# A change to a kernel

A Trainium2 kernel in raw Bass. Each change is traced through the code before it is run; then its result is given, and at the end why.

## The inputs

From the reference program:

~~~python
D_MODEL = 1024
BATCH = 1
SEQ = 256
DEPTH = 2
CHUNK = 64
N_MIXERS = 2
N_A_LAYERS = (DEPTH + 1) // 2
N_B_LAYERS = DEPTH // 2
EPS = 1e-6
RET_HEADS = 4
RET_QK_DIM = D_MODEL // RET_HEADS
RET_V_DIM = 2 * RET_QK_DIM
RET_V_WIDTH = RET_HEADS * RET_V_DIM
RET_IN_WIDTH = 2 * D_MODEL + 2 * RET_V_WIDTH
ROPE_BASE = 10000.0
SGU_BLOCK = 128
SGU_GROUPS = 8
SGU_FFN = 6 * D_MODEL
SGU_HALF = SGU_FFN // 2
SGU_GROUP_DIM = SGU_HALF // SGU_GROUPS
PEER_HEADS = 8
PEER_NKEYS = 128
PEER_EXPERTS = PEER_NKEYS * PEER_NKEYS
PEER_KEY_DIM = 256
PEER_HALF = PEER_KEY_DIM // 2
PEER_TOPK = 16
PEER_TOKEN_BLOCK = 128
DEPTH_2 = 1
MEM_LEN = 256
ATT_WIDTH = D_MODEL // 2
HEAD_DIM = 64
N_ATT_HEADS = ATT_WIDTH // HEAD_DIM
CONV_WIDTH = D_MODEL - ATT_WIDTH
CONV_K = 3
DILATED_PATTERNS = ((128, 1), (512, 4), (2048, 16))
N_MEM_HEADS = 4
MEM_HEAD_DIM = D_MODEL // N_MEM_HEADS
D_FF = 4 * D_MODEL
NORM_EPS = 1e-6
NEG_INF = -1e30
IN_COLS = 3 * ATT_WIDTH + 3 * CONV_WIDTH
def setup_inputs(seed=0):
    out = dict(first_inputs(seed))
    for name, value in second_inputs(seed + 1).items():
        if name != "x":
            out[name + "_2"] = value
    return out
def setup_inputs(seed=0):
    import zlib
    import numpy as np
    out = dict(_drawn_inputs(seed))
    spreads = {}
    factors = {'sgu_b_in': 4.619,
     'sgu_ln_g': 4.043,
     'sgu_ln_b': 7.774,
     'g_mix_2': 3.757,
     'g_attn_out_2': 8.0,
     'g_conv_out_2': 8.0,
     'g_xattn_2': 8.0,
     'g_mem_2': 8.0,
     'g_mlp_2': 4.993,
     'g_final_2': 2.736}
    for name, (base, spread) in spreads.items():
        noise = np.random.default_rng([zlib.crc32(name.encode()), seed]).standard_normal(out[name].shape)
        drawn = base * np.exp(spread * noise) if base else spread * noise
        out[name] = __import__('jax').numpy.asarray(drawn.astype(out[name].dtype))
    for name, factor in factors.items():
        out[name] = (out[name] * factor).astype(out[name].dtype)
    return out
~~~

## The kernel

This version passes the check below. Parts that the changes do not touch are left out, as marked.

~~~python
import collections
from contextlib import ExitStack
import numpy as np
import concourse.bass as bass
from concourse import mybir
F32 = mybir.dt.float32
F32R = mybir.dt.float32r
BF16 = mybir.dt.bfloat16
I32 = mybir.dt.int32
U32 = mybir.dt.uint32
ALU = mybir.AluOpType
ACT = mybir.ActivationFunctionType
AX_X = mybir.AxisListType.X
P = 128
D = 1024
S = 256
TT = S // P
KD = D // P
# ... lines 19 to 21 left out
RET_QK = D // RET_HEADS
# ... lines 23 to 83 left out
    at, before, held = [], [], {}
# ... lines 85 to 96 left out
MODS = [(0, 1), (0, 0), (1, 0), (1, 1), (0, 2), (0, 3), (0, 4), (0, 5), (1, 2), (1, 3), (1, 4), (1, 5)]
MOD = {name: v for v, name in enumerate(MODS)}
STAGED = (6 * [[("arena", 20480), ("arena", 21504), ("mod", 4), ("mod", 5)]])[2:] + 2 * [[("arena", 20480), ("arena", 21504), ("arena", 17920), ("arena", 18944)]] \
    + 2 * [[("arena", 24576), ("mod", 4), ("mod", 5)]] + [[("arena", 24576), ("mod", 5)], [("arena", 21504), ("arena", 22528), ("arena", 23552)]]
SUMMED = [0, 1, 2, 3, 4, 5, 3, 3, 4, 5]
def ada_places():
    place, before, held = [], [], {}
    for v, allowed in enumerate(STAGED):
        free = sorted(allowed, key=lambda a: held.get(a, -1))
        for k in range(KD):
            place.append(free[k % len(free)])
            before.append(held.get(place[-1]))
            held[place[-1]] = v * KD + k
    return place, before
RET_ADAS = [(0, 0)] + 3 * [(1, 1)] + 6 * [(2, 2)] + [(2, 2), (2, 1)]
# ... lines 112 to 117 stand in the diff
    out = [("ret_in", c) for c in range(11)] + [("ret_y", 0), ("ret_y", 1), ("ret_in", 11), ("ret_y", 2), ("ret_y", 3)] + [("ret_out", c) for c in range(2)]
    out += [("query", 0, c) for c in range(4)] + [("peer", 0, t) for t in range(TT)]
    out += [("sgu_v", c) for c in range(6)] + [("sgu_u", c) for c in range(6)] + [("sgu_out", c) for c in range(2)]
# ... lines 121 to 126 left out
def small_in_order():
    def turned(n):
        return [("hT", n, t, g) for t, g in (sorted(ALL, key=lambda p: p[1]) if n in BY_HALVES else ALL)]
    def mods(*vs):
        return [("mod", v, half) for v in vs for half in range(2)]
# ... lines 132 to 149 left out
def two_blocks(nc, w, out):
    MATS = matrices(w)
    blocks, first_block_of = [], {}
    for name, ap, kt, ns in MATS:
        inner = len(ns) if name == ("w_out",) else 1
        for n in ns:
            first_block_of[name + (n,)] = len(blocks) + (n if inner > 1 else ns.index(n) * (kt // BK))
        places = [(n, kb) for n in ns for kb in k_order(name, kt)]
        for n, kb in sorted(places, key=lambda place: place[1]) if inner > 1 else places:
            blocks.append(ap[n, kb].rearrange("p (k n) -> p k n", k=BK))
    SUM = sums_in_order()
    SMALL = small_in_order()
# ... lines 162 to 192 left out
    with ExitStack() as ctx:
        def sb(name, shape, dt=F32):
            return ctx.enter_context(nc.sbuf_tensor(name, shape, dt))
        def sem(name):
            return ctx.enter_context(nc.semaphore(name))
        mod_base = (nc.sbuf_base + 31) // 32 * 32
        mod = sb("mod", [P, 2, 3, D])
        ring_base = (nc.sbuf_base + 31) // 32 * 32
        ring = sb("ring", [P, R, BK, BN])
        arena_base = (nc.sbuf_base + 31) // 32 * 32
        ARENA = 25600
        arena = sb("arena", [P, ARENA])
# ... lines 205 to 216 stand in the diff
        ms = sb("ms", [P, TT])
        eps = sb("eps", [P, 2])
        root = sb("root", [P, TT])
        rstd = sb("rstd", [P, TT])
        hp = [sb("head_even", [P, 8]), sb("head_odd", [P, 8])]
        hs = hp[0]
        col = sb("col", [P, 89])
        first_cols = sb("first_cols", [P, 2, KD])
        def at(name, offset, *shape, dt=F32):
            assert offset + int(np.prod(shape)) <= ARENA, name
            return nc.alloc_sbuf_tensor_at(name, [P, *shape], dt, offset=arena_base + 4 * offset)[:]
        hT_high, hT_low = at("hT_high", 0, KD, S, dt=F32R), at("hT_low", 2048, KD, S, dt=F32R)
# ... lines 229 to 234 stand in the diff
        r_ygT = (at("r_yg_high", 4096, 16, S, dt=F32R), at("r_yg_low", 8192, 16, S, dt=F32R))
        r_v, r_h, r_g = at("r_v", 8192, TT, 2048), at("r_h", 4096, TT, D), at("r_g", 12288, TT, 2048)
# ... lines 237 to 240 left out
        early_raw = [at("early_scores", 6144, BK, BN), nc.alloc_sbuf_tensor_at("early_mod", [P, BK, BN], F32, offset=mod_base + 12288)[:]]
        early_low = [at("early_scores_low", 6144, BK, BN, dt=F32R), nc.alloc_sbuf_tensor_at("early_mod_low", [P, BK, BN], F32R, offset=mod_base + 12288)[:]]
# ... lines 243 to 246 left out
        high_rows = [nc.alloc_sbuf_tensor_at(f"uv_high{i}", [P, 2, D], F32, offset=high_base + 8192 * (2 + i))[:] for i in range(2)]
        uv_rows = arena_rows + high_rows + [spare[:]]
        p_h = nc.alloc_sbuf_tensor_at("p_h", [P, TT, D], F32, offset=gain_base)[:]
# ... lines 250 to 265 left out
        s_stats = nc.alloc_sbuf_tensor_at("s_stats", [P, TT, 6, 6], F32, offset=junk_base)[:]
        s_mean = nc.alloc_sbuf_tensor_at("s_mean", [P, TT, 2], F32, offset=junk_base + 4 * 72)[:]
        m_h = nc.alloc_sbuf_tensor_at("m_h", [P, TT, D], F32, offset=mod_base)[:]
        m_kT = nc.alloc_sbuf_tensor_at("m_kT", [P, KD, S], F32, offset=mod_base + 8192)[:]
        m_v = nc.alloc_sbuf_tensor_at("m_v", [P, TT, D], F32, offset=mod_base)[:]
        m_row_gain = nc.alloc_sbuf_tensor_at("m_row_gain", [P, D], F32, offset=mod_base + 8192)[:]
# ... lines 272 to 284 left out
        part, ss_last = ms, hp[1][:, 0:TT]
        final_gain, mix_gain, x_gain, f_gain, out_gain = gain[:, 0, :], mod[:, 1, 1, :], gain[:, 1, :], gain[:, 0, :], gain[:, 1, :]
# ... lines 287 to 294 left out
        small_ready = sem("small_ready")
# ... lines 296 to 302 left out
        c_ready, ones_ready = sem("c_ready"), sem("ones_ready")
        x_ready, root_ready, h_ready = sem("x_ready"), sem("root_ready"), sem("h_ready")
        first_in = [sem(f"first_in{k}") for k in range(KD)]
# ... lines 306 to 311 stand in the diff
        scores_ready = sem("scores_ready")
        y_sq, y_ms, y_root, yg_ready = sem("y_sq"), sem("y_ms"), sem("y_root"), sem("yg_ready")
        keys_in = sem("keys_in")
# ... lines 315 to 336 left out
            def did(ins, signal=step, value=None):
                if signal is step:
                    count[0] += 1
                    value = count[0]
                ins.then_inc(signal, 1)
                pending[signal.name] = (signal, value)
# ... lines 343 to 357 left out
        def taken_small(name):
            i = SMALL[name]
# ... lines 360 to 362 left out
        def small_of(name):
            return small[SMALL[name] % 2]
# ... lines 365 to 375 left out
        def summed(v):
            return mod[:, SUMMED[v - 2] // 3, SUMMED[v - 2] % 3, :]
# ... lines 378 to 381 left out
        for after, count in zip((25, 25, 26, 27, 28, 29), RET_LATER):
# ... lines 383 to 394 left out
        def load_ada(eng, j):
            (l, part), k, old = MODS[2 + j // KD], j % KD, ADA_BEFORE[j]
            if old is not None:
                eng.wait_ge(ada_used, old + (1 if old % KD == KD - 1 else 2))
# ... lines 399 to 404 left out
            eng.dma_start(ada_rows[ADA_AT[j]], w["ada_w"][l, k * P:(k + 1) * P, part * D:(part + 1) * D]).then_inc(ada_landed[j][0], 16)
        def mod_of(v):
            l, part = MODS[v]
            return mod[:, part // 3, part % 3, :]
# ... lines 409 to 412 left out
        def half(g):
            return slice(g * 512, (g + 1) * 512)
        def wait_mod(eng, v):
            for half in range(2):
                eng.wait_ge(*taken_small(("mod", v, half)))
# ... lines 418 to 450 left out
        def _(pool):
            def load_gain(dst, row, signal):
                pool.dma_start(dst, bc(row.rearrange("(a d) -> a d", a=1), [P, D])).then_inc(signal, 16)
            def gathers(l):
                for s in range(TT * PICKS):
# ... lines 456 to 459 left out
                    if s == OPEN_AT:
                        pool.wait_ge(small_ready, SMALL[("scores", l, 3, TT - 1)] + 1)
# ... lines 462 to 500 left out
            def load_gain_and_bias(v):
                l, part = MODS[v]
# ... lines 503 to 507 left out
                if v > 2:
                    pool.wait_ge(ada_used, KD * (v - 3) + 1)
                if v == 8:
                    pool.wait_ge(bias_zero, 2)
                pool.dma_start(bias_row[0:1, :], w["ada_b"][l:l + 1, part * D:(part + 1) * D]).then_inc(bias_in, 16)
# ... lines 513 to 539 left out
        def _(pe):
# ... lines 541 to 543 left out
            def open_small(name):
                i = SMALL[name]
                if i >= 2:
                    pe.wait_ge(small_taken[i % 2], i // 2)
            def split(i):
                if i in low_by_pool:
                    pe.wait_ge(w_low_pool, low_by_pool.index(i) + 1)
                else:
                    pe.wait_ge(w_low, low_by_dve.index(i) + 1)
# ... lines 553 to 585 left out
            def columns_product(name, mat, n, rhs, kt=KD, before=None, parts=None, during=None, tiles=range(4)):
# ... lines 587 to 590 left out
                for kb in parts:
# ... lines 592 to 595 left out
                    for nt in tiles:
                        if during and kb == parts[0]:
                            during(nt)
                        for k in range(BK):
                            kk = kb * BK + k
                            n_tile = slice(nt * P, (nt + 1) * P)
# ... lines 602 to 607 left out
            def first_columns_product():
# ... lines 609 to 611 left out
                for kb in range(2):
                    i = first_block_of[name] + kb
                    high, low = ring_high[:, high_at[i]], raw_lows[raw_at[i]]
                    for term, (a, b) in enumerate(((high, hT[0]), (high, hT[1]), (low, hT[0]))):
# ... lines 616 to 619 left out
                        for k in range(BK):
# ... lines 621 to 623 left out
                            for nt in range(4):
                                n_tile = slice(nt * P, (nt + 1) * P)
                                mm = nc.tensor.matmul(acc[:, nt // 2, nt % 2 * S:(nt % 2 + 1) * S], a[:, k, n_tile], b[:, kk, :],
                                                      start=(kk == 0 and nt % 2 == 0 and term == 0), stop=(kk == KD - 1 and term == 2),
# ... lines 628 to 633 stand in the diff
                    name = ("mod", v, half)
                    open_small(name)
                    nc.tensor.matmul(small_of(name)[:, :], ones[:], rows[:, half * 512:(half + 1) * 512],
                                     start=True, stop=True).then_inc(small_ready, 1)
            def sum_first_columns(v):
                pe.wait_ge(first_used, KD + v)
                name = ("first_mod", v)
                open_small(name)
                for f in range(KD):
                    mm = nc.tensor.matmul(small_of(name)[:, f:f + 1], first_rows[KD - 1][:, 1 - v, f * P:(f + 1) * P], ones[:, 0:1],
                                          start=True, stop=True)
                mm.then_inc(small_ready, 1)
            def keep_running(name, count):
                open_small(name)
                for _ in range(count):
                    nc.tensor.matmul(small_of(name)[:, :].rearrange("p (a b) -> p a b", b=P), ident[:],
                                     ones[:].unsqueeze(1).broadcast_to([P, 4, P]), start=True, stop=True)
            def keep_warm(name, count):
                open_sum(name)
                for _ in range(count):
                    nc.tensor.matmul(sum_of(name)[:, 0, :].rearrange("p (a b) -> p a b", b=P), ident[:],
                                     ones[:].unsqueeze(1).broadcast_to([P, 4, P]), start=True, stop=True)
            def turn_group(n, h, t, g):
                pe.wait_ge(h_ready, h_count(n, t, g))
                name = ("hT", n, t, g)
                open_small(name)
                for k in range(4):
                    mm = nc.tensor.transpose(small_of(name)[:, k * P:(k + 1) * P],
                                             h[:, t, (4 * g + k) * P:(4 * g + k + 1) * P], ident[:])
                mm.then_inc(small_ready, 1)
# ... lines 664 to 693 left out
            def retention():
# ... lines 695 to 697 left out
                def attend(h):
# ... lines 699 to 702 left out
                    open_small(name)
                    sc = small_of(name)
                    for jt in range(TT):
                        o = sc[:, 0:S] if jt == 0 else sc[:, S:S + P]
                        for half in range(2):
                            mm = nc.tensor.matmul(o, r_kT[:, 2 * h + half, jt * P:(jt + 1) * P],
                                                  r_qT[:, 2 * h + half, jt * P:S], start=(half == 0), stop=(half == 1))
                    mm.then_inc(small_ready, 1)
# ... lines 711 to 721 left out
                def turn_head(h):
                    pe.wait_ge(yg_ready, h + 1)
                    for b in (2 * h, 2 * h + 1):
                        name = ("ygT", b)
                        open_small(name)
                        for q in range(4):
                            t, f = q % 2, 2 * b + q // 2
                            mm = nc.tensor.transpose(small_of(name)[:, q * P:(q + 1) * P], r_g[:, t, f * P:(f + 1) * P], ident[:])
                        mm.then_inc(small_ready, 1)
                def in_last_chunk(kb):
                    if kb == 0:
                        sum_mod(4)
# ... lines 734 to 754 left out
            def peer(l):
# ... lines 756 to 797 left out
                def scores(c):
                    pe.wait_ge(keys_in, 16 * (l + 1))
                    pe.wait_ge(*taken_sum(("query", l, c)))
                    for t in range(TT):
# ... lines 802 to 806 left out
                        mm.then_inc(small_ready, 1)
# ... lines 808 to 825 left out
                for t in range(TT):
                    open_small(("scores", l, 0, t))
                    head_scores(small_of(("scores", l, 0, t)), t, (0, 1) if t else (1,)).then_inc(small_ready, 1)
                columns_product(("query", l, 1), ("query", l), 1, hT, parts=(0,), tiles=(1, 2, 3))
                columns_product(("query", l, 1), ("query", l), 1, hT, parts=(1,))
                def between(s):
                    if s in PIECES:
                        piece = PIECES.index(s) + 8
# ... lines 834 to 838 left out
                    if s == TAKE_AT[3] + 4:
                        sum_mod(7 + 4 * l)
                    if l == 0 and s in SUM_AT:
                        if SUM_AT[s] == 3:
                            pe.wait_ge(mod_gain_used, 1)
                        sum_mod(SUM_AT[s])
                    if l == 1 and s in MEM_AT:
                        turn_rows(6, m_h, (MEM_AT.index(s),))
# ... lines 847 to 850 left out
                    if s in TILE_AT:
                        if l == 1:
                            pe.wait_ge(kv_taken, 4)
                        step = TILE_AT.index(s)
# ... lines 855 to 861 left out
                for i in range(UNITS):
# ... lines 863 to 867 left out
                    for k in range(h * TOPK, (h + 1) * TOPK):
# ... lines 869 to 875 left out
                        for half in range(2):
                            mm = nc.tensor.matmul(acc[:, half, :], p_diag[:, n % DIAGS, :], v[:, half * 512:(half + 1) * 512],
                                                  start=(k == 0), stop=(k == PICKS - 1))
                            if s == TT * PICKS - 1 and half == 0:
# ... lines 880 to 884 left out
            def memory_block(c, kb):
# ... lines 886 to 892 left out
                for k in range(BK):
                    kk = kb * BK + k
                    if c < 2:
                        for nt in range(4):
                            n_tile = slice(nt * P, (nt + 1) * P)
# ... lines 898 to 907 left out
                mm.then_inc(kv_ready if kb == 1 else w_used, 1)
            def sgu():
                turn_rows(2, p_h, (1,))
# ... lines 911 to 920 stand in the diff
                def mix(b):
                    name = ("mixed", b)
                    open_small(name)
                    for q in range(2):
                        f = 2 * b + q
                        for t in range(TT):
                            mm = nc.tensor.matmul(small_of(name)[:, q * S + t * P:q * S + (t + 1) * P],
                                                  s_v[:, t, f * P:(f + 1) * P], s_wsT[:, f // (CU // GROUPS), :],
                                                  start=True, stop=True)
                    mm.then_inc(small_ready, 1)
# ... lines 931 to 938 left out
                rows_product(("sgu_out", 1), ("sgu_out",), 1, s_us, CU, lambda kb: sum_mod(10) if kb == 2 else None, apart=2)
            def softmax_turned(tag, h, blocks_of):
                name = (tag + "T", h)
                open_small(name)
                for q, src in enumerate(blocks_of):
                    mm = nc.tensor.transpose(small_of(name)[:, q * P:(q + 1) * P], src, ident[:])
                mm.then_inc(small_ready, 1)
            def hybrid():
# ... lines 947 to 962 left out
                def att_out(b):
# ... lines 964 to 966 left out
                    open_small(name)
                    for j in range(2):
                        h, pT = 2 * b + j, b_pT[b % 2][:, j, :]
                        o = [small_of(name)[:, (2 * t + j) * HD:(2 * t + j + 1) * HD] for t in range(TT)]
# ... lines 971 to 974 left out
                    mm.then_inc(small_ready, 1)
# ... lines 976 to 999 left out
                for t in range(TT):
                    pe.wait_ge(arow_ready, t + 1)
                    name = ("att_rows", t)
                    open_small(name)
                    for q in range(4):
                        mm = nc.tensor.transpose(small_of(name)[:, q * P:(q + 1) * P], b_att[:, t, q * P:(q + 1) * P], ident[:])
                    mm.then_inc(small_ready, 1)
# ... lines 1007 to 1010 left out
                for c in range(2):
# ... lines 1012 to 1015 left out
                    if c == 0:
                        pe.wait_ge(sq_ready, 1)
                        open_small(("conv_sq",))
                        for q in range(4):
                            mm = nc.tensor.matmul(small_of(("conv_sq",))[:, 0:S], ones[:], b_sq[:, q, :], start=(q == 0), stop=(q == 3))
                        mm.then_inc(small_ready, 1)
# ... lines 1022 to 1029 left out
            def memory():
# ... lines 1031 to 1042 left out
                def attend(h):
                    pe.wait_ge(*taken_small(("mattT", h)))
                    name = ("matto", h)
                    open_small(name)
                    for e in range(2):
                        for m in range(2):
                            mm = nc.tensor.matmul(small_of(name)[:, e * S:(e + 1) * S],
                                                  m_v[:, m, h * S + e * P:h * S + (e + 1) * P], n_pT[:, h % 2, m, :],
                                                  start=(m == 0), stop=(m == 1))
                    mm.then_inc(small_ready, 1)
# ... lines 1053 to 1080 left out
                rows_product(("o_mem", 1), ("o_mem",), 1, n_oT, KD, first_half)
            def mlp():
                for c in range(8):
# ... lines 1084 to 1090 stand in the diff
            sum_first_columns(0)
            sum_first_columns(1)
            retention()
# ... lines 1094 to 1100 left out
        def _(dve):
# ... lines 1102 to 1105 left out
            def lows(upto):
                while split_blocks[0] <= upto:
                    i = split_blocks[0]
                    if i not in low_by_pool:
                        dve.wait_ge(w_high, i + 1)
                        did(V.tensor_tensor(raw_lows[raw_at[i]], raws[raw_at[i]], ring_high[:, high_at[i]].bitcast(F32), ALU.subtract),
                            w_low, low_by_dve.index(i) + 1)
                    split_blocks[0] += 1
            lowered = [0]
            def low_of(dst, high, full, name=None, signal=(dve_step, None)):
                lowered[0] += 1
                dve.wait_ge(t_high, lowered[0])
                did(V.tensor_tensor(dst, full, high.bitcast(F32), ALU.subtract), *(taken_small(name) if name else signal))
            def lows_hT(n, groups=ALL):
                for t, g in groups:
                    name = ("hT", n, t, g)
                    place = (slice(None), slice(4 * g, 4 * g + 4), slice(t * P, (t + 1) * P))
                    low_of(hT_low[place], hT_high[place], small_of(name)[:, :].rearrange("p (k t) -> p k t", t=P), name)
            ada_done, scaled = [0], [0]
# ... lines 1125 to 1130 stand in the diff
                        dve.wait_ge(bias_in, 16 * (v - 1))
                    if j:
                        dve.wait_ge(ada_used, j)
                    if k == KD - 1 and v > 7:
                        dve.wait_ge(small_ready, SMALL[("mod", v - 1, 1)] + 1)
                    did(V.scalar_tensor_tensor(out=summed(v) if k == KD - 1 else rows, in0=rows, scalar=col[:, k:k + 1], in1=ada_rows[ADA_AT[j - 1]] if k else bias_row,
                                               op0=ALU.mult, op1=ALU.add), ada_used, j + 1)
# ... lines 1138 to 1149 left out
            def scale_row(v):
                scaled[0] += 1
                dve.wait_ge(mod_gain_in, 16 * scaled[0])
                for half in range(2):
                    name, part = ("mod", v, half), slice(half * 512, (half + 1) * 512)
                    dve.wait_ge(small_ready, SMALL[name] + 1)
                    did(V.scalar_tensor_tensor(out=mod_of(v)[:, part], in0=small_of(name)[:, :], scalar=1.0, in1=mod_gain[:, part],
# ... lines 1157 to 1159 left out
            def norm(n, src, dst, scale, shift=None, shift_mod=None, begun=False):
# ... lines 1161 to 1175 left out
                for t, g in ALL:
                    if n == 6:
                        ins = V.scalar_tensor_tensor(out=dst[:, t, half(g)], in0=src[:, t, half(g)], scalar=rstd[:, t:t + 1], in1=scale[:, half(g)],
                                                     op0=ALU.mult, op1=ALU.mult)
                    else:
                        ins = V.scalar_tensor_tensor(out=dst[:, t, half(g)], in0=dst[:, t, half(g)], scalar=rstd[:, t:t + 1], in1=shift[:, half(g)],
                                                     op0=ALU.mult, op1=ALU.add)
                    did(ins, h_ready, h_count(n, t, g))
            def finish_tile(n, t, h, shift):
# ... lines 1185 to 1187 left out
                for g in range(2):
                    did(V.scalar_tensor_tensor(out=h[:, t, half(g)], in0=h[:, t, half(g)], scalar=rstd[:, t:t + 1], in1=shift[:, half(g)],
# ... lines 1190 to 1213 left out
            def product_by_halves(n, name, g, scale):
                dve.wait_ge(sum_ready, SUM[name] + 1)
                for t in range(TT):
                    xc = x[:, t, half(g)]
# ... lines 1218 to 1221 left out
                    did(V.tensor_tensor(b_h[:, t, half(g)], xc, scale[:, half(g)], ALU.mult), h_ready, h_count(n, t, g))
# ... lines 1223 to 1237 left out
            def first_modulations():
# ... lines 1239 to 1260 left out
                for v in range(2):
                    name = ("first_mod", v)
                    dve.wait_ge(small_ready, SMALL[name] + 1)
# ... lines 1264 to 1314 left out
            def retention():
                def decayed(h):
                    name = ("ret_s", h)
                    dve.wait_ge(small_ready, SMALL[name] + 1)
# ... lines 1319 to 1597 left out
            def sgu():
# ... lines 1599 to 1636 left out
                for b in range(CU // 2):
                    name = ("mixed", b)
                    dve.wait_ge(small_ready, SMALL[name] + 1)
# ... lines 1640 to 1667 left out
            def hybrid():
                def att_max(b):
                    name, stat = ("att", b), b_stat[:, b % 2]
                    dve.wait_ge(sum_ready, SUM[name] + 1)
                    for t in range(TT):
                        part, keys = slice(t * P, t * P + (t + 1) * P), (t + 1) * P
# ... lines 1674 to 1685 left out
                def att_take(b):
                    name, split_heads = ("atto", b), dict(t=TT, j=2)
                    dve.wait_ge(small_ready, SMALL[name] + 1)
# ... lines 1689 to 1740 left out
                dve.wait_ge(small_ready, SMALL[name] + 1)
                did(V.tensor_scalar(b_rs, small_of(name)[:, 0:S], 1.0 / 512, EPS, ALU.mult, ALU.add), *taken_small(name))
# ... lines 1743 to 1760 left out
            def memory():
# ... lines 1762 to 1785 left out
                for h in range(0, MEM_HEADS, 2):
# ... lines 1787 to 1794 left out
                    for g in (h, h + 1):
                        name = ("matto", g)
                        low_of(n_oT[1][:, 2 * g:2 * g + 2, :].rearrange("p e t -> p (e t)"),
                               n_oT[0][:, 2 * g:2 * g + 2, :].rearrange("p e t -> p (e t)"), small_of(name)[:, :], name)
# ... lines 1799 to 1806 left out
            def mlp():
# ... lines 1808 to 1820 left out
                def add_scaled(c, t):
                    name, xc = ("down", c), x[:, t, half(c)]
# ... lines 1823 to 1832 left out
                for t in range(TT):
                    one = slice(t, t + 1)
# ... lines 1835 to 1839 left out
                    dve.wait_ge(root_ready, norm_count(9, t))
                    did(V.reciprocal(ss[:, one], root[:, one]))
                    settle()
                    did(V.tensor_scalar(f_out[:, t, :], f_out[:, t, :], ss[:, one], None, ALU.mult))
                    settle()
                    dve.sem_inc(out_ready, 1)
            did(V.memset(ones[:], 1.0), ones_ready, 1)
            did(V.memset(eps[:], EPS), ones_ready, 2)
            did(V.memset(bias_row, 0.0), bias_zero, 1)
            first_modulations()
            retention()
            peer(0)
            sgu()
# ... lines 1853 to 1857 left out
        def _(act):
# ... lines 1859 to 1861 left out
            def highs(upto):
                while split_blocks[0] <= upto:
# ... lines 1864 to 1867 left out
                    did(A.activation(ring_high[:, high_at[i]], raws[raw_at[i]], ACT.Copy), w_high, i + 1)
                    split_blocks[0] += 1
            raised = [0]
            def high_of(dst, full):
                raised[0] += 1
                did(A.activation(dst, full, ACT.Copy), t_high, raised[0])
# ... lines 1874 to 1886 left out
            def first_half_root(n):
# ... lines 1888 to 1891 left out
                did(A.activation(part[:], ss[:], ACT.Identity, scale=1.0 / D, bias=eps[:, 0:1]))
                settle()
            def last_half_root(n, t):
                one = slice(t, t + 1)
                act.wait_ge(x_ready, norm_count(n, t))
                square(x[:, t, 512:D], ss_last[:, one])
                did(A.activation(root[:, one], ss_last[:, one], ACT.Sqrt, scale=1.0 / D, bias=part[:, one]), root_ready, norm_count(n, t))
            def tile_root(n, t):
                one = slice(t, t + 1)
# ... lines 1901 to 1904 left out
            def last_tile_root(l):
                n, one = (5 if l else 2), slice(1, 2)
# ... lines 1907 to 1909 left out
                did(A.activation(part[:, one], ss[:, one], ACT.Identity, scale=1.0 / D, bias=eps[:, 0:1]))
# ... lines 1911 to 1913 left out
            def final_tile_square(t):
                one = slice(t, t + 1)
                act.wait_ge(final_rows, t + 1)
                did(A.activation(junk[:], b_h[:, t, :], ACT.Square, accum_out=ss_last[:, one]), final_sq, t + 1)
            def final_tile_root(t):
                one = slice(t, t + 1)
# ... lines 1920 to 1922 left out
            def take_hT(n, groups=ALL):
                for t, g in groups:
                    name = ("hT", n, t, g)
                    act.wait_ge(small_ready, SMALL[name] + 1)
                    high_of(hT_high[:, 4 * g:4 * g + 4, t * P:(t + 1) * P],
                            small_of(name)[:, :].rearrange("p (k t) -> p k t", t=P))
            def take_first_tile(n):
                for g in range(2):
                    name = ("hT", n, 0, g)
                    take_small(name, p_hT[:, 4 * g:4 * g + 4, :], small_of(name)[:, :].rearrange("p (k t) -> p k t", t=P))
            def take_small(name, dst, src):
                act.wait_ge(small_ready, SMALL[name] + 1)
                did(A.activation(dst, src, ACT.Copy), *taken_small(name))
            def take_sum(name, dst, func=ACT.Copy):
                act.wait_ge(sum_ready, SUM[name] + 1)
# ... lines 1938 to 1943 stand in the diff
                    take_small(name, mod_of(v)[:, half * 512:(half + 1) * 512], small_of(name)[:, :])
            def retention():
                for c in range(4):
# ... lines 1947 to 1955 left out
                def yg_high(h):
                    for b in (2 * h, 2 * h + 1):
                        act.wait_ge(small_ready, SMALL[("ygT", b)] + 1)
                        high_of(r_ygT[0][:, 2 * b:2 * b + 2, :].rearrange("p f t -> p (f t)"), small_of(("ygT", b))[:, :])
# ... lines 1960 to 1973 left out
                for c in range(4):
                    if c == 3:
                        root_table()
                        head_root(0)
                        head_root(1)
# ... lines 1979 to 1985 stand in the diff
                head_root(3)
                yg_high(1)
                highs(first + 2)
# ... lines 1989 to 1994 stand in the diff
                first_half_root(1)
                load_keys(0)
                last_half_root(1, 0)
# ... lines 1998 to 2002 left out
            def peer(l):
# ... lines 2004 to 2009 left out
                def take_scores(c):
                    for t in range(TT):
                        name = ("scores", l, c, t)
                        heads = slice(0 if c or t else S, 512)
                        take_small(name, p_s[:, c, t, heads], small_of(name)[:, heads])
                first = query_first[l]
                act.wait_ge(head_ready, l + 1)
                did(A.activation(p_qT[:, 0, 0:2, 0:P], sum_of(("query", l, 1))[:, 0, 0:S].rearrange("p (a t) -> p a t", t=P), ACT.Copy), head_taken, l + 1)
# ... lines 2018 to 2020 left out
                did(A.activation(p_s[:, 0, 0, 0:S], sum_of(("query", l, 1))[:, 1, 0:S], ACT.Copy), first_copied, l + 1)
                highs(first + 3)
                act.wait_ge(query_head, l + 1)
                did(A.activation(p_qT[:, 0, 0:2, :].rearrange("p a t -> p (a t)"), sum_of(("query", l, 0))[:, 0, :], ACT.Copy))
                act.wait_ge(sum_ready, SUM[("query", l, 0)] + 1)
                did(A.activation(p_qT[:, 0, 2:4, :].rearrange("p a t -> p (a t)"), sum_of(("query", l, 0))[:, 1, :], ACT.Copy),
# ... lines 2027 to 2031 left out
                for i in range(UNITS):
                    if l == 1 and i - KV_UNIT in (2, 4, 6, 8):
# ... lines 2034 to 2036 left out
                        did(A.activation(dst, pair[kv_pair][:, :, :], ACT.Copy), kv_taken, c + 1)
                    for k in range(TOPK):
# ... lines 2039 to 2046 left out
                        did(A.activation(p_w[:, d:d + 1], p_act[:, d:d + 1], ACT.Copy, scale=p_gate[:, s % PICKS:s % PICKS + 1]))
# ... lines 2048 to 2050 left out
                        did(A.activation(p_diag[:, n % DIAGS, :], ident[:], ACT.Copy, scale=p_w[:, d:d + 1]), diag_ready, n + 1)
# ... lines 2052 to 2062 left out
                        if s == TAKE_AT[3] + 6:
                            take_mod(7 + 4 * l)
                        if l == 0 and s - 2 in SUM_AT:
                            take_mod(SUM_AT[s - 2])
                        if l == 1 and k == 10 and KV_UNIT <= i < KV_UNIT + 8:
                            highs(kv_first + i - KV_UNIT + 2)
                        if l == 1 and s - 2 in MEM_AT:
                            t = MEM_AT.index(s - 2)
# ... lines 2071 to 2081 left out
                    final_tile_square(1)
                    final_tile_root(1)
                take_hT(2 if l == 0 else 5, ((1, 0), (1, 1)))
# ... lines 2085 to 2100 stand in the diff
                    for q in range(4):
                        f = 4 * c + q
                        did(A.activation(s_u[:, f, :], sum_of(name)[:, q // 2, q % 2 * S:(q % 2 + 1) * S], ACT.Gelu_apprx_tanh,
# ... lines 2104 to 2124 left out
            def hybrid():
# ... lines 2126 to 2133 left out
                def take_turned(b):
                    for j in range(2):
                        name = ("attT", 2 * b + j)
                        take_small(name, b_pT[b % 2][:, j, :], small_of(name)[:, 0:384])
# ... lines 2138 to 2155 left out
                for tap, dst in ((1, b_sq), (2, b_tap)):
                    for q in range(4):
                        did(A.activation(dst[:, q, :], b_uT[:, q, tap:tap + S], ACT.Copy,
# ... lines 2159 to 2169 left out
                for t in range(TT):
                    act.wait_ge(small_ready, SMALL[("att_rows", t)] + 1)
                    high_of(b_mT[0][:, 0:4, t * P:(t + 1) * P], small_of(("att_rows", t))[:, :].rearrange("p (k t) -> p k t", t=P))
# ... lines 2173 to 2179 left out
            def memory():
# ... lines 2181 to 2190 left out
                def turned_and_out(h):
                    for g in (h, h + 1):
                        take_small(("mattT", g), n_pT[:, g % 2, :, :].rearrange("p m t -> p (m t)"), small_of(("mattT", g))[:, :])
                    for g in (h, h + 1):
                        act.wait_ge(small_ready, SMALL[("matto", g)] + 1)
                        high_of(n_oT[0][:, 2 * g:2 * g + 2, :].rearrange("p e t -> p (e t)"), small_of(("matto", g))[:, :])
# ... lines 2197 to 2229 left out
                highs(block_after(("down",), 1))
                for t in range(TT):
                    last_half_root(9, t)
# ... lines 2233 to 2238 stand in the diff
                square(x[:, t, :], ss[:, t:t + 1])
            did(A.activation(root[:], ss[:], ACT.Sqrt, scale=1.0 / D, bias=eps[:, 0:1]), root_ready, 1)
# ... lines 2241 to 2244 left out
            for t, g in ALL:
                did(A.activation(r_h[:, t, half(g)], x[:, t, half(g)], ACT.Copy, scale=rstd[:, t:t + 1]), h_ready, h_count(0, t, g))
            for t, g in ALL:
                name = ("hT", 0, t, g)
                take_small(name, r_xT[:, 4 * g:4 * g + 4, t * P:(t + 1) * P], small_of(name)[:, :].rearrange("p (k t) -> p k t", t=P))
# ... lines 2250 to 2264 left out
def shape_constants():
# ... lines 2266 to 2279 left out
    half = RET_QK // 2
    inv_freq = (1.0 / (f(ROPE_BASE) ** (np.arange(half, dtype=f) / f(half)))).astype(f)
# ... lines 2282 to 2316 left out
~~~

## The check

Each version is built for the chip and then run in the instruction-level simulator with its race detector on. The run must end, and the outputs must be finite and agree with the reference within bounds. A version can fail by a data race, a semaphore race, a deadlock, NaN or inf, wrong values, a read of memory that it has not written, or a refusal by the build. The simulator fills memory that was never written with NaN and refuses most reads of bytes that still belong to an earlier tile.

## Change 1, to the kernel above

~~~diff
--- before.py
+++ after.py
@@ -112,6 +112,8 @@
 RET_LATER = (1, 1, 2, 2, 2, 3)
 SUM_AT = {66: 2, 74: 3}
 FILL = {2: 4, 5: 7}
+SPLIT_SUMS = (4, 5, 6, 8, 9)
+LOW_LATER = 3
 def numbered(names):
     return {name: i for i, name in enumerate(names)}
 def sums_in_order():
@@ -205,12 +207,15 @@
         ring_low = nc.alloc_sbuf_tensor_at("ring_low", [P, R, BK, BN], F32R, offset=ring_base)
         high_base = (nc.sbuf_base + 31) // 32 * 32
         ring_high = sb("ring_high", [P, RH, BK, BN], F32R)
+        spare_base = (nc.sbuf_base + 31) // 32 * 32
         spare = sb("spare", [P, 2, D])
         x = sb("x", [P, TT, D])
         gain_base = (nc.sbuf_base + 31) // 32 * 32
         gain = sb("gain", [P, 2, D])
         ident = sb("ident", [P, P])
+        ones_base = (nc.sbuf_base + 31) // 32 * 32
         ones = sb("ones", [P, P])
+        ones_round = nc.alloc_sbuf_tensor_at("ones_round", [P, P], F32R, offset=ones_base)
         junk_base = (nc.sbuf_base + 31) // 32 * 32
         junk = sb("junk", [P, D], BF16)
         ss = sb("ss", [P, TT])
@@ -229,6 +234,8 @@
         hT = (hT_high, hT_low)
         first_rows = [at(f"first{k}", (8192 + 2048 * k) if k < 7 else 2048, 2, D) for k in range(KD)]
         ada_rows = {a: mod[:, a[1] // 3, a[1] % 3, :] if a[0] == "mod" else at(f"ada{a[1]}", a[1], D) for a in sorted(set(ADA_AT))}
+        mod_low = nc.alloc_sbuf_tensor_at("mod_low", [P, 2, 3, D], F32R, offset=mod_base)
+        row_high = nc.alloc_sbuf_tensor_at("row_high", [P, 2, D], F32R, offset=spare_base)
         mod_gain, bias_row = gain[:, 0, :], gain[:, 1, :]
         r_xT, r_full = at("r_xT", 6144, KD, S), at("r_full", 4096, KD, S)
         r_qT, r_kT = at("r_qT", 4096, KD, S), at("r_kT", 6144, KD, S)
@@ -306,6 +313,7 @@
         first_used, rstd_ready, first_cols_ready, first_low = sem("first_used"), sem("rstd_ready"), sem("first_cols_ready"), sem("first_low")
         ada_in = {a: sem(f"ada_in_{a[0]}{a[1]}") for a in ada_rows}
         ada_used, bias_zero = sem("ada_used"), sem("bias_zero")
+        row_high_ready, row_low_ready, ones_rounded = sem("row_high_ready"), sem("row_low_ready"), sem("ones_rounded")
         mod_gain_in, mod_gain_used = sem("mod_gain_in"), sem("mod_gain_used")
         kv_ready, kv_taken, mem_gain_in = sem("kv_ready"), sem("kv_taken"), sem("mem_gain_in")
         rope_ang, rope_raw, rope_ready = sem("rope_ang"), sem("rope_raw"), sem("rope_ready")
@@ -628,6 +636,18 @@
                                                       skip_group_check=True)
                     mm.then_inc(sum_ready if kb else w_used, 1)
             def sum_mod(v):
+                if v in SPLIT_SUMS:
+                    n = SPLIT_SUMS.index(v)
+                    place = SUMMED[v - 2]
+                    pe.wait_ge(row_high_ready, n + 1)
+                    pe.wait_ge(row_low_ready, n + 1)
+                    for half in range(2):
+                        name, part = ("mod", v, half), slice(half * 512, (half + 1) * 512)
+                        open_small(name)
+                        nc.tensor.matmul(small_of(name)[:, :], ones_round[:], row_high[:, n % 2, part], start=True, stop=False)
+                        nc.tensor.matmul(small_of(name)[:, :], ones_round[:], mod_low[:, place // 3, place % 3, part],
+                                         start=False, stop=True).then_inc(small_ready, 1)
+                    return
                 pe.wait_ge(ada_used, (v - 1) * KD)
                 rows = summed(v)
                 for half in range(2):
@@ -911,10 +931,9 @@
                 second_tile(2, ("sgu_v", 0), ("sgu_v",), 6)
                 for c in range(1, 6):
                     rows_product(("sgu_v", c), ("sgu_v",), 6 + c, hT, KD)
-                sum_mod(8)
                 for c in range(6):
-                    if c == 3:
-                        sum_mod(9)
+                    if c in (1, 5):
+                        sum_mod(8 + c // 5)
                     columns_product(("sgu_u", c), ("sgu_u",), c, hT)
                 pe.wait_ge(v_ready, TT)
                 pe.wait_ge(ws_zero, 1)
@@ -1084,7 +1103,7 @@
                     columns_product(("up", c), ("up",), c, hT, before=parts_of_hT(8), during=None if c else turn_late(8, b_h))
                 for c in range(2):
                     rows_product(("down", c), ("down",), c, f_a, 32, lambda kb: pe.wait_ge(a_low, kb + 1), apart=2 * c)
-            pe.wait_ge(ones_ready, 2)
+            pe.wait_ge(ones_rounded, 1)
             pe.wait_ge(cst_in, 16)
             turn_rows(0, r_h)
             keep_running(("first_mod", 0), 4)
@@ -1125,6 +1144,11 @@
             def adas(count):
                 for j in range(ada_done[0], ada_done[0] + count):
                     v, k = 2 + j // KD, j % KD
+                    if k == LOW_LATER and v - 1 in SPLIT_SUMS:
+                        n, place = SPLIT_SUMS.index(v - 1), SUMMED[v - 3]
+                        dve.wait_ge(row_high_ready, n + 1)
+                        did(V.tensor_tensor(mod_low[:, place // 3, place % 3, :], mod[:, place // 3, place % 3, :], row_high[:, n % 2, :].bitcast(F32), ALU.subtract),
+                            row_low_ready, n + 1)
                     rows = ada_rows[ADA_AT[j]]
                     dve.wait_ge(*ada_landed[j])
                     if k == 0:
@@ -1938,6 +1962,12 @@
                 did(A.activation(dst, sum_of(name)[:, :, :], func), *taken_sum(name))
             def columns(t):
                 return t.rearrange("p (a b) t -> p a (b t)", b=2)
+            def row_split(v):
+                n, place = SPLIT_SUMS.index(v), SUMMED[v - 2]
+                if n >= 2:
+                    act.wait_ge(small_ready, SMALL[("mod", SPLIT_SUMS[n - 2], 1)] + 1)
+                act.wait_ge(ada_used, (v - 1) * KD)
+                did(A.activation(row_high[:, n % 2, :], mod[:, place // 3, place % 3, :], ACT.Copy), row_high_ready, n + 1)
             def take_mod(v):
                 for half in range(2):
                     name = ("mod", v, half)
@@ -1979,7 +2009,11 @@
                         take_mod(4)
                         highs(first)
                         yg_high(0)
+                    if c == 1:
+                        row_split(4)
                     highs(block_after(("ret_in",), 8 + c))
+                    if c == 2:
+                        row_split(5)
                     take_sum(("ret_in", 8 + c), r_g[:, :, c * 512:(c + 1) * 512], ACT.Silu)
                 root_table()
                 head_root(2)
@@ -1989,6 +2023,7 @@
                 yg_high(2)
                 highs(first + 3)
                 yg_high(3)
+                row_split(6)
                 highs(first + 4)
                 take_mod(5)
                 highs(query_first[0] + 1)
@@ -2085,16 +2120,21 @@
                 act.wait_ge(uv_used, TT * PICKS * (l + 1))
             def sgu():
                 for c in range(6):
+                    if c == 5:
+                        row_split(8)
                     highs(block_after(("sgu_v",), 6 + c))
                     act.wait_ge(v_raw, c + 1)
                     vc = s_v[:, :, c * BN:(c + 1) * BN]
                     did(A.activation(vc, vc, ACT.Gelu_apprx_tanh), v_gelu, c + 1)
-                take_mod(8)
                 for c in range(6):
                     name = ("sgu_u", c)
+                    if c == 5:
+                        take_mod(9)
                     highs(block_after(("sgu_u",), c) - (c == 5))
-                    if c == 3:
-                        take_mod(9)
+                    if c == 1:
+                        take_mod(8)
+                    if c == 2:
+                        row_split(9)
                     act.wait_ge(sum_ready, SUM[name] + 1)
                     if c == 3:
                         act.wait_ge(v_gained, TT)
@@ -2233,6 +2273,7 @@
             act.wait_ge(c_in, 16)
             act.wait_ge(ones_ready, 2)
             did(A.activation(col[:, 0:KD], col[:, 0:KD], ACT.Silu), c_ready, 1)
+            did(A.activation(ones_round[:], ones[:], ACT.Copy), ones_rounded, 1)
             root_table()
             act.wait_ge(x_in, 16)
             for t in range(TT):
~~~

### Trace

1. The hunks, in the order of the diff:
- Constants `SPLIT_SUMS = (4, 5, 6, 8, 9)` and `LOW_LATER = 3`.
- `ones_round` is a second F32R tensor laid over `ones`; `spare_base` and `ones_base` record addresses.
- `mod_low` is an F32R tensor laid over `mod`; `row_high` is an F32R tensor laid over `spare`.
- Three semaphores: `row_high_ready`, `row_low_ready`, `ones_rounded`.
- PE `sum_mod` uses two F32R matmuls for the listed v.
- PE `sgu`: `sum_mod(8)` moves before column chunk 1, `sum_mod(9)` before chunk 5.
- The PE start waits for `ones_rounded` instead of `ones_ready`.
- DVE `adas` makes the low part at k == 3 of the next vector.
- ACT `row_split`, called in retention (4, 5, 6) and sgu (8, 9); `take_mod(8)` and `take_mod(9)` move.
- ACT rounds `ones` at the start.

2. Operands. `ones_round[:]` is stationary [128, 128], and `row_high[:, n % 2, part]` and `mod_low[...]` are moving [128, 512], all F32R. The output is 512 fp32 columns, which fits one 2 KiB bank. Both terms share one group, `start=True, stop=False` then `start=False, stop=True`, with nothing between them on PE, so the second accumulates over bits set by the first (the Trainium skill, "PSUM — Partial Sum Buffer"). Each F32R operand is written under its F32R name: by ACT Copy into `ones_round` and `row_high`, and by DVE subtract into `mod_low`. These tensors add no bytes.

3. Does the in-place rounding of `ones` race with a reader? ACT waits `ones_ready` 2, so the memset with value 1 is complete. PE waits `ones_rounded` 1 before `turn_rows(0, r_h)` and `keep_running`. The dropped wait on `ones_ready` is implied by ACT's own wait. Rounding 1.0 leaves 1.0, so later fp32 readers see the same value. Every printed reader of `ones` is on PE, which closes it.

4. Indices. `SUMMED[v-2]` gives v=4:2, v=5:3, v=6:4, v=8:3, v=9:3. In `adas` the low part is made when v−1 is listed, and its place is `SUMMED[v-3]`, the same entry. The j values are 27 (v=5, k=3) for 4, 35 for 5, 43 for 6, 59 for 8 and 67 for 9. The increments of `row_low_ready` are 1 to 5 in that order, and `row_high_ready` rises in ACT's order 4, 5, 6, 8, 9. Each semaphore has one incrementing engine, so no value can be met by another engine's increment.

5. Does DVE read the sum before its write lands? The summed row 4 is j=23, `ada_used` 24. ACT waits `ada_used` (4−1)·8 = 24, then raises `row_high_ready`; DVE waits for that before j=27's low part. This orders both ACT's read before the in-place overwrite and DVE's own earlier write. PE waits on both semaphores. Every printed access is ordered.

6. Is a `row_high` half overwritten early? The halves are 0, 1, 0, 1, 0. `row_split(6)` (n=2) waits for `("mod", 4, 1)`, `row_split(8)` waits for 5, and `row_split(9)` waits for 6. The second half-sum's increment follows all earlier PE matmuls, and matmuls complete in program order by the Trainium skill, "TensorE: Matmul & The Clock Gate". That closes the reuse.

7. `spare` also holds a gather row in `uv_rows`. ACT ends peer with `act.wait_ge(uv_used, TT * PICKS * (l + 1))`, so the splits of 8 and 9 follow peer 0's row uses. In the other direction, gathers need indices derived from scores, which come on PE after the split mod sums (4, 5 and 6 before peer 0, 8 and 9 before peer 1). The position of `sum_mod(6)` is left out, but its row supplies a modulation of peer's own norm, ahead of the query products. No printed access contradicts the order.

8. Does staging overwrite a low part? Places 4 and 5 are staging for v=2..5, 8 and 9, and place 5 for v=10. v=6 and v=7 stage only in the arena, so place 4 stays free of staging from j=39 until v=8 rows load. The load guard after `load_ada`'s first wait is left out. Place 3 is shared by 8 and 9: j=63 writes it only after `dve.wait_ge(small_ready, SMALL[("mod", v - 1, 1)] + 1)`, which now follows PE's reading of `mod_low` for 8. `take_mod(9)` writes place 3 per half, after that half's product. `take_mod(4)` does likewise in place 2. No overlap remains in the printed lines.

9. Retention progress. `RET_ADAS` sums to 2 per chunk for 1 to 3 (6), then 4 per chunk: 22 after chunk 7, 26 after 8, 30 after 9, 34 after 10, 37 after 11. `row_split(4)` needs 24, reached in chunk 8, whose highs ACT gave at c == 0. It sits before chunk 9's highs, which chunk 8 does not need. Low 4 (j=27) comes in chunk 9. `row_split(5)` needs 32, reached in chunk 10, after its highs. Low 5 (j=35) is in chunk 11, and `sum_mod(4)` in the last chunk needs only low 4. No cycle arises.

10. `row_split(6)` needs 40. `RET_LATER` takes 37 to 38, 39, 41, 43, 45, 48, so the third group reaches it. ACT has already issued `highs(first + 3)`. Low 6 is in the fifth group. DVE's exact placement of those groups and PE's `sum_mod(6)` are left out; the counts fit a third group beside block first+2 or first+3, while a later placement could stall.

11. Sgu progress. ACT at v chunk 5 waits `ada_used` 56 before that chunk's highs. Could the rows of v=8 finish only after lows of chunk 5? DVE's sgu lines are left out. PE then reaches `sum_mod(8)` after u chunk 0, needing j=59's low part; ACT is at c == 1, after that chunk's highs, and has taken chunk 0. Then j=63 may run, `ada_used` reaches 64, and `row_split(9)` at c == 2 after its highs proceeds. `sum_mod(9)` before chunk 5 needs j=67. ACT's `take_mod(9)` comes before chunk 5's highs, and PE's sum needs none of them. PE order and ACT order agree: take 8 then chunk 1, take 9 then chunk 5. DVE's j=71 waits for mod 9, which PE sums before its chunk 5.

12. Small-slot order. PE still opens hT 2, mod 8, mod 9, mixed in that sequence; only sum products moved around them. ACT and DVE take them in the same sequence, so `small_taken` counts still match the numbering.

13. Weighing. Data ordering, aliasing, dtype and slot order close in printed lines. The open risk is a stall from DVE row placement, most in sgu at `row_split(8)` and at j=63, where lines are left out; nothing printed forms a cycle. The riskiest new access is the in-place `mod_low` write, closed by `dve.wait_ge(row_high_ready, n + 1)` and PE's wait for `row_low_ready`. The forecast is a pass, with a deadlock as the chief alternative.

Verdict before the run: it passes the check (chance of passing: 71 in 100).

### Result

The version read memory that it had not written, or went out of bounds.

~~~text
RuntimeError: Attempt to read data for sbuf tensor ones (id: 15) accessed memory that's potentially conflicting with
  - ones_round_50 (line 218, 
~~~

## Trying a fix

The message reports a read under the name `ones` (id 15) that meets bytes of `ones_round_50`, whose allocation is line 218 of the changed file; the text is cut after "line 218, ". The change places the F32R tensor `ones_round` at `ones_base`, over all of `ones`. DVE fills `ones`, ACT reads it and its new Copy writes the same bytes as `ones_round`, so they now belong to that tensor. PE waits for `ones_rounded` and then multiplies with `ones[:]`, likely first in `keep_running`. Equal bits do not help. `keep_warm`, `sum_first_columns`, the unsplit `sum_mod` and `conv_sq` read the same way. A repair has to give every reader after the Copy the owning tensor. Rebinding the name `ones` reaches them all without extra space. In printed lines, bytes of `mod` and `spare` are written again before such reads.

~~~diff
--- before.py
+++ after.py
@@ -215,6 +215,7 @@
         ident = sb("ident", [P, P])
         ones_base = (nc.sbuf_base + 31) // 32 * 32
-        ones = sb("ones", [P, P])
+        ones_plain = sb("ones", [P, P])
         ones_round = nc.alloc_sbuf_tensor_at("ones_round", [P, P], F32R, offset=ones_base)
+        ones = ones_round[:].bitcast(F32)
         junk_base = (nc.sbuf_base + 31) // 32 * 32
         junk = sb("junk", [P, D], BF16)
@@ -1868,5 +1869,5 @@
                     settle()
                     dve.sem_inc(out_ready, 1)
-            did(V.memset(ones[:], 1.0), ones_ready, 1)
+            did(V.memset(ones_plain[:], 1.0), ones_ready, 1)
             did(V.memset(eps[:], EPS), ones_ready, 2)
             did(V.memset(bias_row, 0.0), bias_zero, 1)
@@ -2274,5 +2275,5 @@
             act.wait_ge(ones_ready, 2)
             did(A.activation(col[:, 0:KD], col[:, 0:KD], ACT.Silu), c_ready, 1)
-            did(A.activation(ones_round[:], ones[:], ACT.Copy), ones_rounded, 1)
+            did(A.activation(ones_round[:], ones_plain[:], ACT.Copy), ones_rounded, 1)
             root_table()
             act.wait_ge(x_in, 16)
~~~

The memset and the Copy's input use `ones_plain`, before ownership changes. Every later `ones` is an F32 view of `ones_round`, the form already used for `ring_high`. No bytes, semaphores or counts change. A reader in a left-out line that runs before the Copy would fail. The first fault also stopped the run early, so the stall risk of `row_split(6)`, `row_split(8)` and j=63 remains untested, as does ownership in `mod` and `spare`. A pass remains more likely. Chance of passing: 70 in 100.

The patched version passed the check.

The pass confirms that the conflict was between the two names. It tested the three hunks together, and it was not run on a chip. The same instructions touch the same bytes, so the patch only quiets the check and gives nothing up. "A repair has to give every reader" is too strong: separate storage, where it fits, would serve too. "In printed lines, bytes of `mod` and `spare`" guesses at left-out lines: neither the gather loads into `spare` nor the write of vector 6's modulation over its low part in `mod` is printed.

## Why change 1 failed

The rule is in the stated check: the simulator "refuses most reads of bytes that still belong to an earlier tile". Before the change `ones` was the only printed name for those bytes, so no second owner existed.

For this pair the checker alone objects: the code orders memset, Copy and matmul by semaphores, and both names see 1.0.

The trace in hindsight. Step 3 went wrong. It said "Rounding 1.0 leaves 1.0, so later fp32 readers see the same value" and closed on value and order, without asking under which tensor name those readers look. Step 2 checked only that each F32R operand is written under its F32R name, which is half of the question. `keep_running` stands in print after PE's new wait, with no write to `ones` between, so the conflict could be seen before any run.

Step 3 also says every printed reader of `ones` is on PE, yet ACT's rounding Copy reads it too. Step 13 was also wrong to say that aliasing closes in printed lines. It called the in-place `mod_low` write the riskiest access and ranked a deadlock as the main alternative. The patched version leaves that write and the sum schedule as they were and passes, so neither failed the check. The counts of steps 4, 9 and 10 recount correctly (22, 26, 30, 34, 37; then 38, 39, 41, 43, 45, 48).

To carry over. When a change lays a second named tensor over an existing one and writes through the new name, list every later read through the old name and require a write under that name in between, or give that reader the owning tensor, even if the bytes keep their value: the simulator refuses most such reads.
